# A change to a kernel

A Trainium2 kernel in raw Bass. Each change is traced through the code before it is run; then its result is given, and at the end why.

## The inputs

From the reference program:

~~~python
D_MODEL = 1024
BATCH = 1
SEQ = 512
DEPTH = 2
DEC_BATCH = 8
DEC_SEQ = 1
PAST_LEN = 256
PAGE_SIZE = 128
N_SSD_LAYERS = DEPTH // 2
N_ATTN_LAYERS = DEPTH - N_SSD_LAYERS
SSD_EXPAND = 2
SSD_D_INNER = SSD_EXPAND * D_MODEL
SSD_HEAD_DIM = 64
SSD_N_HEADS = SSD_D_INNER // SSD_HEAD_DIM
SSD_N_GROUPS = 4
SSD_HEADS_PER_GROUP = SSD_N_HEADS // SSD_N_GROUPS
SSD_D_STATE = 128
SSD_D_CONV = 4
SSD_CHUNK = 128
SSD_GN = SSD_N_GROUPS * SSD_D_STATE
SSD_CONV_DIM = SSD_D_INNER + 2 * SSD_GN
SSD_IN_DIM = SSD_D_INNER + SSD_CONV_DIM + SSD_N_HEADS
ATTN_N_HEADS = 8
ATTN_HEAD_DIM = D_MODEL // ATTN_N_HEADS // 2
ATTN_V_DIM = 2 * ATTN_HEAD_DIM
ATTN_QK_DIM = ATTN_N_HEADS * 2 * ATTN_HEAD_DIM
ATTN_VO_DIM = ATTN_N_HEADS * ATTN_V_DIM
ROT_DIM = ATTN_HEAD_DIM // 4
ROPE_THETA = 500000.0
Q_BLOCK = 128
D_FF = 4 * D_MODEL
RMS_EPS = 1e-6
kernel_name = 'yoco_mamba2_diffattn_decode_step'
~~~

The reference program's inputs, by name, type and shape:

~~~text
x_prompt: float32 [1, 512, 1024]
x_sample: float32 [8, 1, 1024]
state_ssm: float32 [1, 8, 32, 64, 128]
state_conv: float32 [1, 8, 3, 3072]
cache_k: float32 [20, 128, 8, 128]
cache_v: float32 [20, 128, 8, 128]
page_table: int32 [8, 2]
ssd_norm_pre: float32 [1, 1024]
ssd_norm_post: float32 [1, 1024]
ssd_w_in: float32 [1, 1024, 5152]
ssd_conv_w: float32 [1, 4, 3072]
ssd_conv_b: float32 [1, 3072]
ssd_dt_bias: float32 [1, 32]
ssd_a_log: float32 [1, 32]
ssd_d: float32 [1, 32]
ssd_gate_norm: float32 [1, 2048]
ssd_w_out: float32 [1, 2048, 1024]
mlp_norm_pre: float32 [2, 1024]
mlp_norm_post: float32 [2, 1024]
mlp_w_up: float32 [2, 1024, 4096]
mlp_w_down: float32 [2, 4096, 1024]
kv_norm: float32 [1024]
w_kv: float32 [1024, 2048]
attn_norm_pre: float32 [1, 1024]
attn_norm_post: float32 [1, 1024]
attn_w_q: float32 [1, 1024, 1024]
attn_lambda_q1: float32 [1, 64]
attn_lambda_k1: float32 [1, 64]
attn_lambda_q2: float32 [1, 64]
attn_lambda_k2: float32 [1, 64]
attn_subln: float32 [1, 128]
attn_w_o: float32 [1, 1024, 1024]
~~~

## The kernel

This version passes the check below. Parts that the changes do not touch are left out, as marked.

~~~python
import math
from contextlib import ExitStack
import concourse.bass as bass
from concourse import mybir
F32 = mybir.dt.float32
F32R = mybir.dt.float32r
I32 = mybir.dt.int32
ACT = mybir.ActivationFunctionType
ALU = mybir.AluOpType
AXX = mybir.AxisListType.X
P = 128
D = 1024
SEQ = 512
NB = 8
T = SEQ + NB
HALF = T // 2
KT = D // P
NH_SSD, NG, NCH = 32, 4, 4
NPAIR = NH_SSD // 2
HG = NH_SSD // NG
NCONV = 24
AH = 8
PAGES = 2
# ... lines 24 to 26 left out
QK_SCALE = 64.0 ** -0.5
# ... lines 28 to 35 left out
C_ID, C_ONE, C_UP, C_SL, C_MASK, C_PERM = range(6)
# ... lines 37 to 40 left out
BLOCK0, TILE0 = {}, {}
_b = _m = 0
for _n, _mt, _kb in GEMMS:
    BLOCK0[_n], TILE0[_n] = _b, _m
# ... lines 45 to 48 left out
RAW, SPL = 4, 2
def build(nc, wblk, wdt, x_t, pvec, consts, rope, ssm_in, conv_in, kcache, vcache, ptab,
# ... lines 51 to 55 left out
    def sem(name):
        return ctx.enter_context(nc.semaphore(name))
    O_H, O_A, O_HID, O_Y, O_F = 0, 16640, 49920, 116480, 149760
    O_RAW, O_SPL, O_SM = 166400, 182784, 199168
# ... lines 60 to 62 left out
    hH = at("hidH", [P, 16, T], O_HID, F32R)
    hL = at("hidL", [P, 16, T], O_HID + 33280, F32R)
# ... lines 65 to 70 left out
    cst = at("cst", [P, 6, P], O_SM)
# ... lines 72 to 77 left out
    misc = at("misc", [P, 160], o + 6240)
# ... lines 79 to 118 left out
    dex = at("dex", [P, 3, P], s0 + 9760)
# ... lines 120 to 127 left out
    kT = at("kT", [P, AH, T], O_Y)
    qT = at("qT", [P, AH, T], O_Y + 16640)
    vT = at("vT", [P, AH, T], O_F)
    vtok = at("vtok", [P, NCH, AH * P], O_HID + 16640)
    oT = at("oT", [P, AH, T], O_HID)
    ropt = at("ropt", [P, 2, T], O_HID + 49920)
    pr = at("probs", [P, 4, 2, SEQ], O_A + 16640)
    attT = at("attT", [P, 4, SEQ], O_HID + 54080)
    ktile = at("ktile", [P, 4, AH, P], O_A + 16640)
    vtile = at("vtile", [P, 4, AH, P], O_HID + 33280)
# ... lines 138 to 140 left out
    qz = at("qz", [P, AH, NB, 2], a0)
    kz = at("kz", [P, AH, NB, 2], a0 + 512)
    sT = at("sT", [P, PAGES, P], a0 + 1024)
    sE = at("sE", [P, 257], a0 + 2048)
    satt = at("satt", [P, PAGES, 64], a0 + 3104)
    snb = at("snb", [P, 64], a0 + 3616)
    cmb = at("cmb", [P, 64], a0 + 3872)
    ov = at("ov", [P, 64], a0 + 4128)
    osq = at("osq", [P, 2, T], a0 + 4416)
    orr = at("orr", [P, 2, T], a0 + 8576)
    onm = at("onm", [P, KT, T], O_F)
    GP = [ctx.enter_context(nc.psum_tensor(f"GP{i}", [P, 2, 512], F32)) for i in range(2)]
    WP = [ctx.enter_context(nc.psum_tensor(f"WP{i}", [P, 2, 512], F32)) for i in range(2)]
    G = [GP[i // 2][:, i % 2, :] for i in range(4)]
    W = [WP[i // 2][:, i % 2, :] for i in range(4)]
    def cc(i):
        return cst[:, i, :]
# ... lines 158 to 161 left out
    in_one, in_pv, in_par = sem("in_ones"), sem("in_params"), sem("in_consts")
    in_x = [sem(f"in_x{i}") for i in range(4)]
    raw_in = [sem(f"raw_in{i}") for i in range(RAW)]
    w_hi, w_lo = sem("w_hi"), sem("w_lo")
    blk = sem("blk_used")
    taken = sem("taken")
    mm0 = sem("x_sumsq")
    r0 = sem("r_first")
    dve, act = sem("dve_step"), sem("act_step")
    sq0, alo, ahi, hg_s = sem("sq0"), sem("a_lo"), sem("a_hi"), sem("x_gained")
    ax = [sem("x_even"), sem("x_odd")]
    wd_s, dt_mm, dt_u, dt_l, dt_s, dt_tr, dtx_mm, dtx_s, sda_s, adt_s, dex_mm, dex_s = (sem(n) for n in (
        "wdt_split", "dt_mm", "dt_u", "dt_ln", "dt_ready", "dt_transposed", "dt_spread", "dtx_ready", "sample_adt",
        "adt_ready", "decay_mm", "decay_ready"))
    xr_in, cv, sil = sem("xr_in"), sem("conv_done"), sem("silu_done")
    cs_in, scv, pss = sem("convstate_in"), sem("sample_conv"), sem("sample_silu")
    xz = sem("xr_zero")
    tr_mm, xd_s, xe_s, bt_mm, bt_s, st_mm, h_s, cb_mm, cb_s = (sem(n) for n in (
        "x_transposed", "xdt_ready", "xde_ready", "b_transposed", "btok_ready", "state_mm", "state_ready", "cb_mm", "cb_ready"))
    ua_s, sg_mm, sg_s, md_s, yd_mm, eb_s, yo_mm, y_s = (sem(n) for n in (
        "uadt_ready", "seg_mm", "seg_exp", "mdec_ready", "ydiag_mm", "e_ready", "yoff_mm", "y_ready"))
    hs_in = [sem("hs_in0"), sem("hs_in1")]
    hs_new, hx_s, bc_mm, bc_s, ys_s, sdx_s = sem("hs_new"), sem("hs_terms"), sem("bcast_mm"), sem("bcast_ready"), sem("ysample"), sem("sdx_ready")
    z_g, z_sq, z_gs = sem("z_gated"), sem("z_sq"), sem("z_sum")
    g_mm, g_r, g_hi, g_lo = sem("gn_mm"), sem("gn_r"), sem("gn_hi"), sem("gn_lo")
    g_n = [sem("gn_third_tiles"), sem("gn_other_tiles")]
    f_s, sqf, accf, ps_mm, rp_s = sem("f_ready"), sem("f_sq"), sem("f_acc"), sem("post_mm"), sem("post_r")
    h_n, sqh, pr_mm, r_s = sem("h_new"), sem("h_sq"), sem("pre_mm"), sem("pre_r")
    fr_s = sem("f_scaled")
    u_sq, u_hi, u_lo = sem("up_sq"), sem("up_hi"), sem("up_lo")
    qlo, qhi = sem("q_lo"), sem("q_hi")
    rp_in, rt_mm, kq_s = sem("rope_in"), sem("rot_mm"), sem("kq_ready")
    vt_mm, vk_s = sem("v_transposed"), sem("vtok_ready")
    sc_mm, mx_s, ex_s, att_s, at_mm, at_s, av_mm, o_s = (sem(n) for n in (
        "score_mm", "score_max", "probs_exp", "att_ready", "att_transposed", "attT_ready", "av_mm", "o_ready"))
    lm_s, lm_mm, lm_e, lm_r = sem("lam_prod"), sem("lam_mm"), sem("lam_exp"), sem("lam_ready")
    pt_in = sem("ptab_in")
    kp_in = [sem(f"kpage_in{i}") for i in range(4)]
    vp_in = [sem(f"vpage_in{i}") for i in range(4)]
    kz_s = sem("kz_ready")
# ... lines 202 to 209 stand in the diff
    class Own:
        def __init__(self, eng, s):
            self.eng, self.s, self.n = eng, s, 0
        def __call__(self, ins):
            self.n += 1
            ins.then_inc(self.s, 1)
            self.eng.wait_ge(self.s, self.n)
    def sub_norm(h, rsqrt):
        sc = nc.scalar
        sc.wait_ge(on_mm, h + 1)
        if h >= 2:
            sc.wait_ge(ox_s, h - 1)
        rsqrt(orr[:, h % 2, :], GP[h % 2], P, or_s)
# ... lines 223 to 226 left out
    def gate_sq(sc, m):
        sc.wait_ge(z_g, m + 1)
        if m % 4 == 0:
            sc.activation(gs[:, m // 4, :], yT[:, m, :], ACT.Square).then_inc(z_sq, 1)
        else:
            if gate_sums(m - 2) > 0:
                sc.wait_ge(z_gs, gate_sums(m - 2))
            sc.activation(zq[:, m % 2, :], yT[:, m, :], ACT.Square).then_inc(z_sq, 1)
# ... lines 235 to 241 left out
    deb = dex[:, 1, :].rearrange("p (c h) -> p c h", c=NCH)
    cdb = dex[:, 0, :].rearrange("p (c h) -> p c h", c=NCH)
    def hb(src, c, g):
        return src[:, c, g * HG:(g + 1) * HG].unsqueeze(2).broadcast_to([P, HG, 64])
# ... lines 246 to 248 left out
    def _(sp):
        sp.dma_start(cst[:, 0:2, :], consts[:, 0:2, :]).then_inc(in_one, 16)
# ... lines 251 to 255 left out
        sp.dma_start(cst[:, 2:6, :], consts[:, 2:6, :]).then_inc(in_par, 16)
# ... lines 257 to 261 left out
        def stream(a, b):
            with sp.Fori(a // RAW, b // RAW) as i:
                for s in range(RAW):
                    sp.wait_ge(w_lo, i * RAW + (s + 1 - RAW))
                    sp.dma_start(raw[:, s, :], wblk[bass.ds(i * RAW + s, 1), :, :].rearrange("o p n -> p (o n)")
                                 ).then_inc(raw_in[s], 16)
        zb, kb, ob = BLOCK0["z"] + RAW, BLOCK0["q"] + RAW, BLOCK0["o"] + RAW
        stream(RAW, zb)
        sp.wait_ge(cv, NCONV)
        sp.dma_start(pconv, pcv[:, :, :]).then_inc(st_out, 16)
        sp.wait_ge(taken, NCONV)
# ... lines 273 to 276 left out
        sp.wait_ge(y_s, NPAIR)
        sp.wait_ge(fin_out, 16 * NG)
        for m in range(2):
            sp.dma_start(hs[:, m, :, :], ssm_in[m, :, :, :]).then_inc(hs_in[m], 16)
        for m in range(NPAIR):
# ... lines 282 to 286 left out
            if m + 2 < NPAIR:
                sp.wait_ge(hs_out[m % 2], 16 * (m // 2 + 1))
                sp.wait_ge(ys_s, m + 1)
                sp.dma_start(hs[:, m % 2, :, :], ssm_in[m + 2, :, :, :]).then_inc(hs_in[m % 2], 16)
        stream(zb + NPAIR, kb)
        sp.wait_ge(blk, BLOCK0["q"])
# ... lines 293 to 298 left out
        vb = BLOCK0["v"]
        stream(kb, vb)
        sp.wait_ge(blk, BLOCK0["k"])
        for n in range(4):
            page(n, kcache, ktile, kp_in)
        for m in range(8 + RAW):
# ... lines 305 to 322 stand in the diff
            sp.dma_start(y_t[:, m, :], hT[:, m, :]).then_inc(y_out, 16)
        sp.wait_ge(st_out, 32)
        sp.wait_ge(fin_out, 16 * NG)
        for i in range(2):
            sp.wait_ge(hs_out[i], 16 * NPAIR // 2)
        sp.wait_ge(kv_out, 32)
        sp.wait_ge(y_out, 16 * KT)
    @block.gpsimd
    def _(pool):
        def split(i, s, first):
            d = s % SPL
            pool.wait_ge(raw_in[s], i * 16 + 16)
            if not (first and s < SPL):
                pool.wait_ge(blk, i * RAW + (s + 1 - SPL))
            pool.tensor_tensor(wH[:, d, :].rearrange("p (k n) -> p k n", k=8),
                               raw[:, s, :].rearrange("p (k n) -> p k n", k=8),
                               cst[:, C_ONE:C_ONE + 1, :].broadcast_to([P, 8, P]), ALU.mult).then_inc(w_hi, 1)
# ... lines 340 to 342 left out
        def stream(a, b):
            while a < b and (a % RAW or a == 0 or b - a < RAW):
                n = min(RAW, b) if a == 0 else 1
                for j in range(n):
                    split((a + j) // RAW, (a + j) % RAW, a == 0)
                a += n
            m = (b - a) // RAW
            if m > 1:
                with pool.Fori(a // RAW, a // RAW + m) as i:
                    for s in range(RAW):
                        split(i, s, False)
                a += m * RAW
            for j in range(a, b):
                split(j // RAW, j % RAW, False)
# ... lines 357 to 360 left out
        stream(0, SPL)
# ... lines 362 to 365 left out
        stream(SPL, BLOCK0["z"] + SPL)
        def masked_adt(k):
            if k >= 2:
                pool.wait_ge(sg_mm, k - 1)
            for dst, src in ((uH, adH), (uL, adL)):
                pool.tensor_tensor(dst[:, k % 2, :].rearrange("p (c l) -> p c l", c=NCH),
                                   cst[:, C_UP:C_UP + 1, :].broadcast_to([P, NCH, P]),
                                   src[:, :].bitcast(F32).rearrange("p (c h) -> p c h", c=NCH)[:, :, k:k + 1]
                                   .broadcast_to([P, NCH, P]), ALU.mult).then_inc(ua_s, 1)
# ... lines 375 to 385 left out
        at_ = BLOCK0["z"] + SPL
        stream(at_, BLOCK0["out"] + SPL)
        at_ = BLOCK0["out"] + SPL
        for q in range(NPAIR):
            if q % 3:
                pool.wait_ge(g_r, q // 4 + 1)
                pool.tensor_tensor(yT[:, q, :], yT[:, q, :], rg[:, q // 4, :], ALU.mult).then_inc(g_n[1], 1)
        for p, nxt in enumerate(("up0a", "q", "up1a")):
# ... lines 394 to 399 stand in the diff
    def _(pe):
        def three(out, lh, ll, rh, rl, first, last):
            pe.matmul(out, lh, rh, start=first, stop=False)
            pe.matmul(out, lh, rl, start=False, stop=False)
            return pe.matmul(out, ll, rh, start=False, stop=last)
        def tile(name, m, b, inH, inL, wait_taken, each_k=None):
            nk = BLOCKS[name]
            par = m[1]
            if wait_taken:
                pe.wait_ge(taken, m[0] - 1)
            for kb in range(nk):
                d = (b[1] + kb) % SPL
                pe.wait_ge(w_lo, b[0] + kb + 1)
                for k in range(8):
                    if each_k is not None:
                        each_k(kb * 8 + k)
                    for h in range(2):
                        o_ = G[2 * par + h][:, 0:HALF]
                        lh, ll = wH[:, d, k * P:(k + 1) * P], wL[:, d, k * P:(k + 1) * P]
                        kk = kb * 8 + k
# ... lines 420 to 433 stand in the diff
            if a == 0:
                one(0, each_k)
                one(1)
                a = 2
            with pe.Fori(a // 2, e // 2) as i:
                for u in range(2):
                    tile(name, (i * 2 + (m0 + u), (m0 + u) % 2), (i * (2 * nk) + (b0 + u * nk), b0 + u * nk),
                         inH, inL, True)
        pe.wait_ge(in_one, 16)
        for t in range(KT):
            pe.wait_ge(sq0, t + 1)
            for h in range(2):
                ins = pe.matmul(W[h][:, 0:HALF], cc(C_ONE), sq8[:, t, HV[h]], start=t == 0, stop=t == KT - 1)
        ins.then_inc(mm0, 1)
        gemm("xbc", aH, aL, each_k=lambda k: pe.wait_ge(alo, k + 1), tiles=(0, 4))
# ... lines 449 to 454 left out
        gemm("xbc", aH, aL, tiles=(4, 10))
        pe.wait_ge(dt_s, 1)
        for c in range(NCH):
            ins = pe.transpose(W[0][:, c * 32:c * 32 + 32], dts[:, c * P:(c + 1) * P], cst[0:32, C_ID, 0:32])
        ins.then_inc(dt_tr, 1)
        for h in range(NH_SSD):
            e, q = 64 * (h % 2), h // 2
            ins = pe.matmul(W[1][e:e + 64, q * NB:q * NB + NB], cst[0:32, C_ID, h:h + 1].broadcast_to([32, 64]),
                            dts[:, SEQ:T], start=True, stop=True)
        ins.then_inc(dtx_mm, 1)
        gemm("xbc", aH, aL, tiles=(10, 14))
        pe.wait_ge(adt_s, 1)
        pe.matmul(W[3][:, 0:P], cc(C_ONE), adt[:, :], start=True, stop=True)
        pe.matmul(W[3][:, P:2 * P], cc(C_SL), adt[:, :], start=True, stop=True).then_inc(dex_mm, 1)
        gemm("xbc", aH, aL, tiles=(14, 24))
# ... lines 470 to 487 left out
        for g in range(NG):
# ... lines 489 to 513 left out
            for c in range(NCH):
# ... lines 515 to 517 left out
                pe.matmul(G[2 + c % 2][:, :], btok[:, c, :], xde[:, c, :], start=True, stop=True).then_inc(st_mm, 1)
# ... lines 519 to 537 left out
        def z_after(m):
            if m % 4 == 0:
                g = m // 4
                if g == 0:
                    pe.wait_ge(y_s, NPAIR)
# ... lines 543 to 553 left out
        def group_sum(g):
# ... lines 555 to 557 left out
            elif g >= 2:
                pe.wait_ge(g_r, g - 1)
            for h in range(2):
                ins = pe.matmul(W[2 * (g % 2) + h][:, 0:HALF], cc(C_ONE), gs[:, g, HV[h]], start=True, stop=True)
# ... lines 562 to 568 left out
        gemm("z", aH, aL, after=z_next)
        for g in range(2, NG):
            group_sum(g)
        gemm("out", hH, hL, each_k=lambda k: pe.wait_ge(g_lo, k + 1))
        def post_sum(p):
            pe.wait_ge(accf, 8 * p + 8)
            for h in range(2):
                ins = pe.matmul(W[h][:, 0:HALF], cc(C_ONE), acc[:, HV[h]], start=True, stop=True)
            ins.then_inc(ps_mm, 1)
        def next_k(p):
            def each(k):
                pe.wait_ge(sqh, 8 * p + k + 1)
                for h in range(2):
                    ins = pe.matmul(W[2 + h][:, 0:HALF], cc(C_ONE), sqt[:, k % 2, HV[h]], start=k == 0, stop=k == 7)
# ... lines 583 to 585 left out
        def mlp(l):
            for v, s in enumerate("ab"):
                gemm(f"up{l}{s}", aH, aL, each_k=next_k(2 * l) if v == 0 else None)
                gemm(f"down{l}{s}", hH, hL, each_k=lambda k: pe.wait_ge(u_lo, 32 * l + 16 * v + k + 1))
        post_sum(0)
        mlp(0)
        post_sum(1)
        def rotate(n):
            src = qT if n < 8 else kT
            pe.wait_ge(taken, TILE0["q"] + (n // 8 + 1) * 8)
            if n:
                pe.wait_ge(kq_s, n)
# ... lines 598 to 612 stand in the diff
        pe.matmul(W[3][:, 0:2], cc(C_ONE), misc[:, 0:2], start=True, stop=True).then_inc(lm_mm, 1)
# ... lines 614 to 643 stand in the diff
                ins = pe.matmul(G[2 * (n % 2) + j][:, 0:w], qT[64 * j:64 * j + 64, h, i * P:(i + 1) * P],
                                kT[64 * j:64 * j + 64, h, 0:w], start=True, stop=True)
            ins.then_inc(sc_mm, 1)
        def turn(n):
            pe.wait_ge(att_s, n + 1)
            if n >= 2:
                pe.wait_ge(at_s, n - 1)
            for kb in range(n % NCH + 1):
                ins = pe.transpose(W[n % 2][:, kb * P:(kb + 1) * P], pr[:, n % 4, 0, kb * P:(kb + 1) * P], cc(C_ID))
            ins.then_inc(at_mm, 1)
# ... lines 654 to 686 stand in the diff
                ins = pe.matmul(GP[h % 2][:, v, 0:HALF], cc(C_ONE), osq[:, h % 2, HV[v]], start=True, stop=True)
            ins.then_inc(on_mm, 1)
        gemm("o", aH, aL, each_k=lambda k: pe.wait_ge(olo, k + 1))
        post_sum(2)
        mlp(1)
        post_sum(3)
    @block.scalar
    def _(sc):
        own = Own(sc, act)
        A = sc.activation
        def rsqrt(dst, banks, n, signal):
            own(A(dst.rearrange("p (v t) -> p v t", v=2), banks[:, :, 0:HALF], ACT.Ln, scale=1.0 / n,
                  bias=misc[:, 8:9]))
            A(dst, dst, ACT.Exp, scale=-0.5).then_inc(signal, 1)
        LN_EXP = "natural_log_exp_and_others"
        sc.preload_act_table_set(LN_EXP)
        for t in range(KT):
            sc.wait_ge(in_x[t // 2], 16)
            A(sq8[:, t, :], hT[:, t, :], ACT.Square).then_inc(sq0, 1)
        sc.wait_ge(mm0, 1)
        sc.wait_ge(wd_s, 1)
        rsqrt(rpre[:, :], WP[0], D, r0)
        for t in range(KT):
            sc.wait_ge(ax[t % 2], t // 2 + 1)
            A(aH[:, t, :], sq8[:, t, :], ACT.Copy).then_inc(ahi, 1)
        A(ea[:, :], pv[:, PV["a_log"][0]:PV["a_col"][1]], ACT.Exp)
# ... lines 713 to 717 left out
        for m in range(NCONV):
            sc.wait_ge(blk, m + 1)
# ... lines 720 to 722 left out
            A(xr[:, m % 2, 3:3 + HALF], G[g][:, 0:HALF], ACT.Copy).then_inc(xr_in, 1)
            A(xr[:, m % 2, 3 + HALF:3 + SEQ], G[g + 1][:, 0:SEQ - HALF], ACT.Copy).then_inc(xr_in, 1)
            A(xs4[:, m, :, 3], G[g + 1][:, SEQ - HALF:HALF], ACT.Copy).then_inc(taken, 1)
            if m:
                silu_tile(m - 1)
            if m == 6:
# ... lines 729 to 731 left out
                own(A(dtl[:, :], dtl[:, :], ACT.Exp, scale=-1.0))
                A(dtl[:, :], dtl[:, :], ACT.Ln, bias=misc[0:32, 9:10]).then_inc(dt_l, 1)
            elif m == 12:
                sc.wait_ge(dtx_mm, 1)
                A(dtx[:, :, :].rearrange("p q b -> p (q b)"), W[1][:, 0:P], ACT.Copy).then_inc(dtx_s, 1)
            elif m == 16:
                sc.wait_ge(dex_mm, 1)
                sc.wait_ge(sda_s, 1)
                A(dex[:, 0:2, :].rearrange("p q b -> p (q b)"), W[3][:, 0:2 * P], ACT.Exp)
                A(dex[:, 2, :], dex[:, 2, :], ACT.Exp).then_inc(dex_s, 1)
        silu_tile(NCONV - 1)
        sc.preload_act_table_set(LN_EXP)
        for g in range(NG):
            sc.wait_ge(bt_mm, g + 1)
            A(btok[:, :, :].rearrange("p c n -> p (c n)"), W[2][:, :], ACT.Copy).then_inc(bt_s, 1)
            for q in range(4):
                n = 4 * g + q
                for k in range(2 * n, 2 * n + 2):
# ... lines 750 to 752 left out
                    A(dec[:, k % 4, :], W[k % 2][:, :], ACT.Exp).then_inc(sg_s, 1)
                if n >= 2:
                    sc.wait_ge(y_s, n - 1)
                A(ebc[:, n % 2, :], W[2 + n % 2][:, :], ACT.Exp).then_inc(eb_s, 1)
# ... lines 757 to 759 left out
        def rows(dst, j, g):
            for hf in range(2):
                A(dst[:, 4 * hf:4 * hf + 4, :].rearrange("p b n -> p (b n)"), W[2 * j + hf][:, :],
                  ACT.Copy).then_inc(bc_s, 1)
        for m in range(NPAIR):
            if m % 4 == 0:
# ... lines 766 to 769 left out
                else:
                    sc.wait_ge(y_s, NPAIR)
                    sc.wait_ge(fin_out, 16 * NG)
                    sc.wait_ge(sdx_s, 1)
                rows(bbc, 0, g)
                sc.wait_ge(bc_s, 4 * g + 2)
            if m >= 2:
                sc.wait_ge(hs_new, m - 1)
# ... lines 778 to 784 stand in the diff
            if m % 4 == 0:
                if g:
                    sc.wait_ge(ys_s, m)
                rows(cbc, 1, g)
            sc.wait_ge(blk, BLOCK0["z"] + m + 1)
            if m >= 2:
                sc.wait_ge(z_g, m - 1)
            gb = 2 * ((TILE0["z"] + m) % 2)
            A(zs[:, m % 2, HV[0]], G[gb][:, 0:HALF], ACT.Silu)
# ... lines 794 to 802 stand in the diff
            s_, n = gn_place(q)
            sc.wait_ge(s_, n)
            if q == 0:
                for i in range(2):
                    sc.wait_ge(hs_out[i], 16 * NPAIR // 2)
                sc.wait_ge(st_out, 32)
                sc.wait_ge(g_mm, NG)
                sc.wait_ge(ys_s, NPAIR)
            A(hH[:, q, :], yT[:, q, :], ACT.Copy, scale=pc("gate", q)).then_inc(g_hi, 1)
        def boundary(p, gpre, own_f):
            for m in range(KT):
                if own_f:
                    nm = {0: "out", 2: "o"}[p]
                    gb = 2 * ((TILE0[nm] + m) % 2)
                    sc.wait_ge(blk, BLOCK0[nm] + BLOCKS[nm] * (m + 1))
                    A(fT[:, m, HV[0]], G[gb][:, 0:HALF], ACT.Copy)
                    A(fT[:, m, HV[1]], G[gb + 1][:, 0:HALF], ACT.Copy).then_inc(taken, 1)
                    sc.wait_ge(taken, TILE0[nm] + m + 1)
# ... lines 821 to 824 left out
                A(sqt[:, m % 2, :], fT[:, m, :], ACT.Square).then_inc(sqf, 1)
            sc.wait_ge(ps_mm, p + 1)
            rsqrt(rpost[:, :], WP[0], D, rp_s)
            if p == 3:
                return
            for m in range(KT):
                sc.wait_ge(h_n, 8 * p + m + 1)
                A(aH[:, m, :], hT[:, m, :], ACT.Copy, scale=pc(gpre, m)).then_inc(ahi, 1)
                if m >= 2:
                    sc.wait_ge(pr_mm, 8 * p + m - 1)
                A(sqt[:, m % 2, :], hT[:, m, :], ACT.Square).then_inc(sqh, 1)
            if p == 1:
                for m in range(KT):
                    A(hH[:, m, :], hT[:, m, :], ACT.Copy, scale=pc("kv", m)).then_inc(qhi, 1)
            sc.wait_ge(pr_mm, 8 * p + 8)
            rsqrt(rpre[:, :], WP[1], D, r_s)
        def mlp(l):
            for v, s in enumerate("ab"):
                name = f"up{l}{s}"
                for m in range(16):
                    n = 32 * l + 16 * v + m
                    gb = 2 * ((TILE0[name] + m) % 2)
                    sc.wait_ge(blk, BLOCK0[name] + m + 1)
                    if n >= 2:
                        sc.wait_ge(u_sq, n - 1)
                    sc.wait_ge(taken, TILE0[name] + m)
                    A(rel[:, m % 2, HV[0]], G[gb][:, 0:HALF], ACT.Relu)
                    A(rel[:, m % 2, HV[1]], G[gb + 1][:, 0:HALF], ACT.Relu).then_inc(taken, 1)
# ... lines 853 to 855 left out
        def hidden_hi(n, m):
            sc.wait_ge(u_sq, n + 1)
            A(hH[:, m, :], rsq[:, m % 2, :], ACT.Copy).then_inc(u_hi, 1)
# ... lines 859 to 861 left out
        for n in range(16):
            nm, dst = ("q", qT) if n < 8 else ("k", kT)
            if n == 8:
                sc.wait_ge(lm_mm, 1)
                A(misc[:, 2:4], W[3][:, 0:2], ACT.Exp).then_inc(lm_e, 1)
            m = n % 8
            gb = 2 * ((TILE0[nm] + m) % 2)
# ... lines 869 to 916 stand in the diff
                sc.wait_ge(or_s, AH)
                sc.wait_ge(ox_s, AH)
            A(aH[:, h, :], onm[:, h, :], ACT.Copy).then_inc(ohi, 1)
        boundary(2, "mlp_pre1", True)
        mlp(1)
        boundary(3, None, False)
    @block.vector
    def _(v):
        own = Own(v, dve)
        TT, STT, TS = v.tensor_tensor, v.scalar_tensor_tensor, v.tensor_scalar
        own(v.memset(misc[:, 8:9], EPS))
        own(v.memset(misc[:, 9:10], 1.0))
        v.wait_ge(in_pv, 16)
        for t in range(KT):
            v.wait_ge(in_x[t // 2], 16)
            TS(fT[:, t, :], hT[:, t, :], pc("ssd_pre", t), None, ALU.mult).then_inc(hg_s, 1)
# ... lines 933 to 951 left out
        own(v.tensor_copy(slr[:, :], cc(C_SL)))
        own(v.tensor_copy(hmr[:, 64:128], cst[:, C_ONE, 0:64]))
        own(v.tensor_copy(hmr[:, 0:64], cst[:, C_MASK, 0:1].broadcast_to([P, 64])))
        own(v.tensor_copy(hmr[:, 128:192], cst[:, C_MASK, 0:1].broadcast_to([P, 64])))
        for m in range(NCONV):
            if m == 5:
                v.wait_ge(dt_mm, 1)
                TT(dtu[:, :].rearrange("p (v t) -> p v t", v=2), WP[1][0:32, :, 0:HALF],
                   pv[0:32, PV["dt_bias"][0]:PV["dt_bias"][1]].unsqueeze(1).broadcast_to([32, 2, HALF]), ALU.add
                   ).then_inc(dt_u, 1)
            elif m == 7:
# ... lines 963 to 971 left out
            elif m == 14:
                v.wait_ge(dtx_s, 1)
                STT(dex[:, 2, :].rearrange("p (q b) -> p q b", q=NPAIR), dtx[:, :, :], -1.0,
                    ea[:, 32:48].unsqueeze(2).broadcast_to([P, NPAIR, NB]), ALU.mult, ALU.mult).then_inc(sda_s, 1)
# ... lines 976 to 985 left out
        def sample_conv():
            v.wait_ge(cs_in, 16)
            v.wait_ge(taken, NCONV)
# ... lines 989 to 993 left out
            TT(xsc[:, :, :], xsc[:, :, :], pc("conv_b", 0, 24).unsqueeze(2).broadcast_to([P, NCONV, NB]), ALU.add
               ).then_inc(scv, 1)
        def ssd_out(n):
            v.wait_ge(eb_s, n + 1)
            v.wait_ge(yo_mm, n + 1)
            own(TT(ebc[:, n % 2, P:SEQ], G[2 + n % 2][:, P:SEQ], ebc[:, n % 2, P:SEQ], ALU.mult))
            own(STT(yT[:, n, 0:SEQ], yT[:, n, 0:SEQ], pc("d", n), G[n % 2][:, :], ALU.mult, ALU.add))
            TT(yT[:, n, P:SEQ], yT[:, n, P:SEQ], ebc[:, n % 2, P:SEQ], ALU.add).then_inc(y_s, 1)
        for g in range(NG):
# ... lines 1003 to 1008 left out
            TT(cbm[:, :, :], W[3][:, :].rearrange("p (c l) -> p c l", c=NCH),
               cst[:, C_UP:C_UP + 1, :].broadcast_to([P, NCH, P]), ALU.mult).then_inc(cb_s, 1)
# ... lines 1011 to 1016 left out
            for c in range(NCH):
                v.wait_ge(st_mm, g * NCH + c + 1)
                if c == 0:
                    v.tensor_copy(hst[:, 0, :], G[2][:, :]).then_inc(h_s, 1)
                else:
                    v.wait_ge(h_s, g * NCH + c)
                    own(TT(r8(hst[:, c, :]), r8(hst[:, c - 1, :]), hb(cdb, c, g), ALU.mult))
                    TT(hst[:, c, :], hst[:, c, :], G[2 + c % 2][:, :], ALU.add).then_inc(h_s, 1)
# ... lines 1025 to 1031 left out
                    ssd_out(n - 1)
            if g == 1:
                sample_conv()
            ssd_out(4 * g + 3)
        v.wait_ge(pss, 1)
        TT(sdx[:, :, :], yT[:, :, SEQ:T], dtx[:, :, :], ALU.mult).then_inc(sdx_s, 1)
# ... lines 1038 to 1043 stand in the diff
            v.wait_ge(bc_s, 4 * g + 4)
            own(TT(hc[:, :, :], x, cbc[:, :, :], ALU.mult))
            v.tensor_reduce(yss[:, m, :], hc[:, :, :], AXX, ALU.add).then_inc(ys_s, 1)
            v.wait_ge(ys_s, m + 1)
            own(STT(yT[:, m, SEQ:T], yT[:, m, SEQ:T], pc("d", m), yss[:, m, :], ALU.mult, ALU.add))
            v.wait_ge(taken, TILE0["z"] + m + 1)
# ... lines 1050 to 1052 left out
        gate_sum(v, own, NPAIR - 1)
        def gate_lo(q):
            v.wait_ge(g_hi, q + 1)
            STT(hL[:, q, :], yT[:, q, :], pc("gate", q), hH[:, q, :].bitcast(F32), ALU.mult, ALU.subtract
                ).then_inc(g_lo, 1)
        for q in range(0, NPAIR, 3):
# ... lines 1059 to 1062 left out
        gate_lo(NPAIR - 1)
# ... lines 1064 to 1070 left out
        def boundary(p, gpost, gpre, own_f):
# ... lines 1072 to 1085 left out
            if p == 1:
                for m in range(KT):
                    v.wait_ge(qhi, m + 1)
                    STT(hL[:, m, :], hT[:, m, :], pc("kv", m), hH[:, m, :].bitcast(F32), ALU.mult,
                        ALU.subtract).then_inc(qlo, 1)
        def mlp(l):
            v.wait_ge(r_s, 2 * l + 1)
            own(TT(r2[:, :], rpre[:, :], rpre[:, :], ALU.mult))
            def hidden_lo(n, m):
                v.wait_ge(u_hi, n + 1)
                TT(hL[:, m, :], rsq[:, m % 2, :], hH[:, m, :].bitcast(F32), ALU.subtract).then_inc(u_lo, 1)
            p = 1 + 2 * l
            for w, s in enumerate("ab"):
                for m in range(16):
                    n = 32 * l + 16 * w + m
                    v.wait_ge(taken, TILE0[f"up{l}{s}"] + m + 1)
# ... lines 1102 to 1109 left out
                for m in range(KT):
                    gb = 2 * ((TILE0[name] + m) % 2)
                    v.wait_ge(blk, BLOCK0[name] + 2 * (m + 1))
                    v.wait_ge(taken, TILE0[name] + m)
                    if s == "a":
                        own(v.tensor_copy(fT[:, m, HV[0]], G[gb][:, 0:HALF]))
                        v.tensor_copy(fT[:, m, HV[1]], G[gb + 1][:, 0:HALF]).then_inc(taken, 1)
                        v.wait_ge(taken, TILE0[name] + m + 1)
                    else:
                        own(TT(fT[:, m, HV[0]], fT[:, m, HV[0]], G[gb][:, 0:HALF], ALU.add))
                        TT(fT[:, m, HV[1]], fT[:, m, HV[1]], G[gb + 1][:, 0:HALF], ALU.add).then_inc(taken, 1)
                        v.wait_ge(taken, TILE0[name] + m + 1)
# ... lines 1122 to 1129 left out
        v.memset(misc[:, 0:2], 0.0).then_inc(lm_r, 1)
        v.wait_ge(lm_r, 1)
        lam = PV["lam"][0]
        for j in range(2):
            ins = TT(misc[:, j:j + 1], pv[:, lam + 2 * j:lam + 2 * j + 1], pv[:, lam + 2 * j + 1:lam + 2 * j + 2],
# ... lines 1135 to 1140 left out
        def rope_tile(n):
            x = (qT if n < 8 else kT)[:, n % 8, :]
# ... lines 1143 to 1146 left out
            TT(x, rt1[:, :], rt2[:, :], ALU.add).then_inc(kq_s, 1)
            v.wait_ge(kq_s, n + 1)
        for n in range(AH):
            rope_tile(n)
        for j in range(2):
            ins = TS(qz[:, :, :, j], qT[:, :, SEQ:T], pc("jsel", j), None, ALU.mult)
            own(ins) if j == 0 else ins.then_inc(qz_s, 1)
        v.wait_ge(lm_e, 1)
        own(v.memset(misc[:, 4:5], 1.0))
        own(TT(misc[:, 5:6], misc[:, 3:4], misc[:, 2:3], ALU.subtract))
        own(TS(misc[:, 5:6], misc[:, 5:6], -LAM_INIT, None, ALU.add))
        for m in range(AH):
            v.wait_ge(blk, BLOCK0["v"] + m + 1)
            v.wait_ge(taken, TILE0["v"] + m)
            TT(vT[:, m, :].rearrange("p (v t) -> p v t", v=2), GP[(TILE0["v"] + m) % 2][:, :, 0:HALF],
               rpre[:, :].rearrange("p (v t) -> p v t", v=2), ALU.mult).then_inc(taken, 1)
            rope_tile(8 + m)
        v.wait_ge(qz_s, 1)
        for j in range(2):
            TT(kz[:, :, :, j], qz[:, :, :, j], kT[:, :, SEQ:T], ALU.mult).then_inc(kz_s, 1)
        v.wait_ge(s2_mm, 1)
        own(v.tensor_reduce(misc[:, 40:41], W[3][:, 0:257], AXX, ALU.max))
        TS(misc[:, 41:42], misc[:, 40:41], -QK_SCALE, None, ALU.mult).then_inc(s2_s, 1)
        v.wait_ge(sx_s, 1)
        own(v.reciprocal(misc[:, 43:44], misc[:, 42:43]))
        own(STT(misc[:, 44:45], pc("rowj", 1), misc[:, 5:6], pc("rowj", 0), ALU.mult, ALU.add))
        TS(cmb[:, :], pc("pairsel", 0, 64), misc[:, 44:45], misc[:, 43:44], ALU.mult, ALU.mult).then_inc(cm_s, 1)
        def maxima(n):
            i, w, g = n % NCH, (n % NCH + 1) * P, GP[n % 2]
            v.wait_ge(sc_mm, n + 1)
            own(TT(g[:, :, i * P:w], g[:, :, i * P:w], cst[:, C_MASK:C_MASK + 1, :].broadcast_to([P, 2, P]), ALU.add))
# ... lines 1178 to 1202 stand in the diff
        own(TT(ov[:, :], ov[:, :], W[3][:, 0:64], ALU.add))
# ... lines 1204 to 1212 stand in the diff
            TT(aL[:, h, :], onm[:, h, :], aH[:, h, :].bitcast(F32), ALU.subtract).then_inc(olo, 1)
        boundary(2, "attn_post", "mlp_pre1", True)
        mlp(1)
        boundary(3, "mlp_post1", None, False)
    ctx.close()
def kernel(**inputs):
# ... lines 1219 to 1282 left out
    ins = {"wblk": wblk, "wdt": wdt, "x_t": x_t, "pvec": pvec, "consts": consts, "rope": rope, "ssm_in": ssm_in,
           "conv_in": conv_in, "kcache": kcache, "vcache": vcache, "ptab": f["page_table"].reshape(1, -1)}
# ... lines 1285 to 1287 left out
    ins = {k: np.ascontiguousarray(a) for k, a in ins.items()}
# ... lines 1289 to 1305 left out
~~~

## The check

Each version is built for the chip and then run in the instruction-level simulator with its race detector on. The run must end, and the outputs must be finite and agree with the reference within bounds. A version can fail by a data race, a semaphore race, a deadlock, NaN or inf, wrong values, a read of memory that it has not written, or a refusal by the build. The simulator fills memory that was never written with NaN and refuses most reads of bytes that still belong to an earlier tile. The race detector takes semaphore waits and drains, with what follows from them, as order. Queue order serves between TensorE's matmuls and transposes, except in the row-tile case below; on another engine it does not order a compute instruction's write after an earlier compute instruction's read, whatever the distance. It also counts as data races, when nothing orders them, two engines on one PSUM bank and 32-partition quadrant, reads included; two matmuls from different row tiles of one tiling mode into one bank and quadrant; and two Pool instructions in which different Q7 cores both read or both write the same 16 partitions, the cores being counted from each operand's start partition. A wait on an engine's compute instruction covers its earlier compute instructions. Most reads of SBUF or PSUM bytes last written under another tensor's name are refused, padding included.

## Change 1, to the kernel above

~~~diff
--- before.py
+++ after.py
@@ -202,8 +202,9 @@
     qz_s, ss_mm, st_s, s2_mm, s2_s, sx_s, cm_s, sa_mm, sa_s, sv_mm, os_s = (sem(n) for n in (
         "qz_ready", "page_scores", "sT_ready", "score_rows", "row_max", "row_exp", "comb_ready", "satt_mm",
         "satt_ready", "page_av", "o_sample"))
-    oq_s, on_mm, or_s, ox_s, ohi, olo = (sem(n) for n in (
-        "o_sq", "o_mm", "o_r", "o_normed", "o_hi", "o_lo"))
+    on_mm, or_s, ox_s, ohi, olo, cf_s, p1_s = (sem(n) for n in (
+        "o_mm", "o_r", "o_normed", "o_hi", "o_lo", "coefs_ready", "map1_scaled"))
+    oq = [sem("o_sq_even"), sem("o_sq_odd")]
     st_out, fin_out, kv_out, y_out = sem("conv_rows_out"), sem("final_state_out"), sem("kv_out"), sem("y_out")
     hs_out = [sem("hs_out0"), sem("hs_out1")]
     block = ctx.enter_context(nc.Block())
@@ -305,18 +306,21 @@
             b = vb + m
             sp.wait_ge(w_lo, b + 1 - RAW)
             sp.dma_start(raw[:, b % RAW, :], wblk[b, :, :]).then_inc(raw_in[b % RAW], 16)
-            for n in range(4 + 2 * (m - 3), 6 + 2 * (m - 3)):
+            for n in range(4 + 2 * (m - 4), 6 + 2 * (m - 4)):
                 if 4 <= n < NB * PAGES:
                     sp.wait_ge(ss_mm, n - 3)
                     page(n, kcache, ktile, kp_in)
-        sp.wait_ge(kq_s, 16)
-        sp.dma_start(kt_out, kT[:, :, :]).then_inc(kv_out, 16)
-        sp.wait_ge(taken, TILE0["v"] + AH)
-        sp.dma_start(vt_out, vT[:, :, :]).then_inc(kv_out, 16)
+        sp.wait_ge(blk, BLOCK0["o"])
         for n in range(NB * PAGES):
             if n >= 4:
                 sp.wait_ge(sv_mm, n - 3)
             page(n, vcache, vtile, vp_in)
+            if n == 3:
+                sp.wait_ge(kq_s, 16)
+                sp.dma_start(kt_out, kT[:, :, :]).then_inc(kv_out, 16)
+            elif n == 7:
+                sp.wait_ge(taken, TILE0["v"] + AH)
+                sp.dma_start(vt_out, vT[:, :, :]).then_inc(kv_out, 16)
         stream(ob, NBLK)
         for m in range(KT):
             sp.wait_ge(h_n, 24 + m + 1)
@@ -394,6 +398,15 @@
             stream(at_, BLOCK0[nxt] + SPL)
             at_ = BLOCK0[nxt] + SPL
             scale_output(p)
+            if p == 1:
+                stream(at_, BLOCK0["o"] + SPL)
+                at_ = BLOCK0["o"] + SPL
+                pool.wait_ge(o_s, AH * NCH)
+                pool.wait_ge(os_s, 1)
+                for h in range(1, AH, 2):
+                    if h >= 2:
+                        pool.wait_ge(on_mm, h - 1)
+                    pool.tensor_tensor(osq[:, 1, :], oT[:, h, :], oT[:, h, :], ALU.mult).then_inc(oq[1], 1)
         stream(at_, NBLK)
         scale_output(3)
     @block.tensor
@@ -420,14 +433,14 @@
                         ins = three(o_, lh, ll, inH[:, kk, HV[h]], inL[:, kk, HV[h]],
                                     kb == 0 and k == 0, kb == nk - 1 and k == 7)
                 ins.then_inc(blk, 1)
-        def gemm(name, inH, inL, after=None, each_k=None, tiles=None):
+        def gemm(name, inH, inL, after=None, each_k=None, tiles=None, inside=None):
             n = dict((a, b) for a, b, _ in GEMMS)[name]
             nk, m0, b0 = BLOCKS[name], TILE0[name], BLOCK0[name]
             def one(m, hook=None):
                 tile(name, (m0 + m, (m0 + m) % 2), (b0 + m * nk, b0 + m * nk), inH, inL, m0 + m >= 2, hook)
             if after is not None:
                 for m in range(n):
-                    one(m, each_k if m == 0 else None)
+                    one(m, each_k if m == 0 else inside and (lambda k, m=m: inside(m, k)))
                     after(m)
                 return
             a, e = tiles or (0, n)
@@ -598,15 +611,27 @@
             for h in range(2):
                 ins = pe.matmul(W[h][:, 0:HALF], cc(C_PERM), src[:, n % 8, HV[h]], start=True, stop=True)
             ins.then_inc(rt_mm, 1)
-        def page_scores(b):
-            pe.wait_ge(qz_s, 1)
-            for pg in range(PAGES):
-                n = PAGES * b + pg
+        def page_scores(b, k):
+            if b == k == 0:
+                pe.wait_ge(qz_s, 1)
+            pg = k // 4
+            n = PAGES * b + pg
+            if k % 4 == 0:
                 pe.wait_ge(kp_in[n % 4], 16 * (n // 4 + 1))
-                for h in range(AH):
-                    c = pg * P + (h * NB + b) * 2
-                    ins = pe.matmul(W[2][:, c:c + 2], ktile[:, n % 4, h, :], qz[:, h, b, :], start=True, stop=True)
+            for h in (2 * k % AH, 2 * k % AH + 1):
+                c = pg * P + (h * NB + b) * 2
+                ins = pe.matmul(W[2][:, c:c + 2], ktile[:, n % 4, h, :], qz[:, h, b, :], start=True, stop=True)
+            if k % 4 == 3:
                 ins.then_inc(ss_mm, 1)
+        def v_transpose(h):
+            pe.wait_ge(taken, TILE0["v"] + h + 1)
+            if h:
+                pe.wait_ge(vk_s, h)
+            else:
+                pe.wait_ge(lm_e, 1)
+            for c in range(NCH):
+                ins = pe.transpose(W[3][:, c * P:(c + 1) * P], vT[:, h, c * P:(c + 1) * P], cc(C_ID))
+            ins.then_inc(vt_mm, 1)
         gemm("q", aH, aL, each_k=next_k(1))
         pe.wait_ge(r_s, 2)
         pe.wait_ge(lm_s, 1)
@@ -614,30 +639,15 @@
         gemm("k", hH, hL, after=rotate, each_k=lambda k: pe.wait_ge(qlo, k + 1))
         def v_after(m):
             rotate(8 + m)
-            page_scores(m)
-        gemm("v", hH, hL, after=v_after)
-        pe.wait_ge(st_s, 1)
-        pe.wait_ge(lm_e, 1)
-        pe.wait_ge(kz_s, 2)
-        for pg in range(PAGES):
-            pe.transpose(W[3][:, pg * P:(pg + 1) * P], sT[:, pg, :], cc(C_ID))
-        pe.matmul(W[3][:, 256:257], kz[:, :, :, :].rearrange("p h b j -> p (h b j)"), cst[:, C_ONE, 0:1],
-                  start=True, stop=True).then_inc(s2_mm, 1)
-        for h in range(AH):
-            pe.wait_ge(taken, TILE0["v"] + AH)
-            if h >= 2:
-                pe.wait_ge(vk_s, h - 1)
-            for c in range(NCH):
-                ins = pe.transpose(W[h % 2][:, c * P:(c + 1) * P], vT[:, h, c * P:(c + 1) * P], cc(C_ID))
-            ins.then_inc(vt_mm, 1)
-        pe.wait_ge(cm_s, 1)
-        for pg in range(PAGES):
-            pe.matmul(W[2][:, pg * 64:(pg + 1) * 64], sE[:, pg * P:(pg + 1) * P], cmb[:, :], start=True, stop=True)
-        pe.matmul(W[2][:, 128:192], sE[:, 256:257].broadcast_to([P, P]), cmb[:, :], start=True, stop=True
-                  ).then_inc(sa_mm, 1)
+            if m:
+                v_transpose(m - 1)
+        gemm("v", hH, hL, after=v_after, each_k=lambda k: page_scores(0, k), inside=page_scores)
+        v_transpose(AH - 1)
         def scores(n):
             h, i = divmod(n, NCH)
             w = (i + 1) * P
+            if i == 0:
+                pe.wait_ge(kq_s, AH + h + 1)
             if n >= 2:
                 pe.wait_ge(ex_s, 2 * (n - 1))
             for j in range(2):
@@ -654,33 +664,57 @@
         def values(n):
             h, i = divmod(n, NCH)
             pe.wait_ge(at_s, n + 1)
-            if n:
-                pe.wait_ge(o_s, n)
+            if n >= 2:
+                pe.wait_ge(o_s, n - 1)
             for kb in range(i + 1):
-                ins = pe.matmul(W[2][:, 0:P], vtok[:, kb, h * P:(h + 1) * P], attT[:, n % 4, kb * P:(kb + 1) * P],
+                ins = pe.matmul(W[2][:, n % 2 * P:n % 2 * P + P], vtok[:, kb, h * P:(h + 1) * P], attT[:, n % 4, kb * P:(kb + 1) * P],
                                 start=kb == 0, stop=kb == i)
             ins.then_inc(av_mm, 1)
-        def page_values(n):
-            b, pg = divmod(n, PAGES)
-            pe.wait_ge(vp_in[n % 4], 16 * (n // 4 + 1))
-            for h in range(AH):
-                c = h * NB + b
-                ins = pe.matmul(W[3][:, pg * 64 + c:pg * 64 + c + 1], vtile[:, n % 4, h, :], satt[:, pg, c:c + 1],
-                                start=True, stop=True)
-            ins.then_inc(sv_mm, 1)
+        def page_value(n):
+            p, h = divmod(n, AH)
+            b, pg = divmod(p, PAGES)
+            if n == 0:
+                pe.wait_ge(sa_s, 1)
+            if h == 0:
+                pe.wait_ge(vp_in[p % 4], 16 * (p // 4 + 1))
+            c = h * NB + b
+            ins = pe.matmul(W[3][:, pg * 64 + c:pg * 64 + c + 1], vtile[:, p % 4, h, :], satt[:, pg, c:c + 1],
+                            start=True, stop=True)
+            if h == AH - 1:
+                ins.then_inc(sv_mm, 1)
+        scores(0)
+        scores(1)
+        pe.wait_ge(st_s, 1)
+        pe.wait_ge(kz_s, 2)
         pe.wait_ge(vk_s, AH)
-        pe.wait_ge(sa_s, 1)
-        for n in range(AH * NCH + 3):
-            if n < AH * NCH:
+        for pg in range(PAGES):
+            pe.transpose(W[3][:, pg * P:(pg + 1) * P], sT[:, pg, :], cc(C_ID))
+        pe.matmul(W[3][:, 256:257], kz[:, :, :, :].rearrange("p h b j -> p (h b j)"), cst[:, C_ONE, 0:1],
+                  start=True, stop=True).then_inc(s2_mm, 1)
+        for n in range(AH * NCH + 4):
+            if 2 <= n < AH * NCH:
                 scores(n)
-            if 2 <= n < AH * NCH + 2:
-                turn(n - 2)
-            if n >= 3:
-                values(n - 3)
-            if n % 2 and n // 2 < NB * PAGES:
-                page_values(n // 2)
+            if n == 1:
+                pe.wait_ge(cm_s, 1)
+                for pg in range(PAGES):
+                    pe.matmul(W[3][:, 256 + pg * 64:320 + pg * 64], sE[:, pg * P:(pg + 1) * P], cmb[:, :],
+                              start=True, stop=True)
+                pe.matmul(W[3][:, 384:448], sE[:, 256:257].broadcast_to([P, P]), cmb[:, :], start=True, stop=True
+                          ).then_inc(sa_mm, 1)
+            q = 4 * (n - 2) if 2 <= n < AH * NCH + 2 else None
+            if q is not None:
+                page_value(q)
+            if 3 <= n < AH * NCH + 3:
+                turn(n - 3)
+            if q is not None:
+                page_value(q + 1)
+                page_value(q + 2)
+            if n >= 4:
+                values(n - 4)
+            if q is not None:
+                page_value(q + 3)
         for h in range(AH):
-            pe.wait_ge(oq_s, h + 1)
+            pe.wait_ge(oq[h % 2], h // 2 + 1)
             if h >= 2:
                 pe.wait_ge(or_s, h - 1)
             for v in range(2):
@@ -778,7 +812,7 @@
             sc.wait_ge(hs_in[m % 2], 16 * (m // 2 + 1))
             for b in range(NB):
                 A(ht[:, m % 2, b, :], bbc[:, b, :], ACT.Copy, scale=sdx[:, m, b:b + 1])
-            for b in range(NB):
+            for b in range(NB // 2):
                 ins = A(hs[:, m % 2, b, :], hs[:, m % 2, b, :], ACT.Copy,
                         scale=dex[:, 2, m * NB + b:m * NB + b + 1])
             ins.then_inc(hx_s, 1)
@@ -794,9 +828,10 @@
             A(zs[:, m % 2, HV[1]], G[gb + 1][:, 0:HALF], ACT.Silu).then_inc(taken, 1)
             if m:
                 gate_sq(sc, m - 1)
-        gate_sq(sc, NPAIR - 1)
         sc.preload_act_table_set(LN_EXP)
         for g in range(NG):
+            if g == 2:
+                gate_sq(sc, NPAIR - 1)
             sc.wait_ge(g_mm, g + 1)
             rsqrt(rg[:, g, :], WP[g % 2], 512, g_r)
         for q in range(NPAIR):
@@ -869,48 +904,56 @@
             sc.wait_ge(blk, BLOCK0[nm] + m + 1)
             A(dst[:, m, HV[0]], G[gb][:, 0:HALF], ACT.Copy)
             A(dst[:, m, HV[1]], G[gb + 1][:, 0:HALF], ACT.Copy).then_inc(taken, 1)
+        def vtok_copy(h):
+            sc.wait_ge(vt_mm, h + 1)
+            A(vtok[:, :, h * P:(h + 1) * P], W[3][:, :].rearrange("p (c n) -> p c n", c=NCH), ACT.Copy
+              ).then_inc(vk_s, 1)
+        for h in range(AH - 1):
+            vtok_copy(h)
         sc.wait_ge(ss_mm, NB * PAGES)
         A(sT[:, :, :].rearrange("p g c -> p (g c)"), W[2][:, 0:2 * P], ACT.Copy).then_inc(st_s, 1)
-        def vtok_copy(h):
-            sc.wait_ge(vt_mm, h + 1)
-            A(vtok[:, :, h * P:(h + 1) * P], W[h % 2][:, :].rearrange("p (c n) -> p c n", c=NCH), ACT.Copy
-              ).then_inc(vk_s, 1)
-        for h in range(2):
-            vtok_copy(h)
+        vtok_copy(AH - 1)
         sc.wait_ge(s2_s, 1)
         A(sE[:, :], W[3][:, 0:257], ACT.Exp, scale=QK_SCALE, bias=misc[:, 41:42], accum_out=misc[:, 42:43]
           ).then_inc(sx_s, 1)
-        for h in range(2, AH):
-            vtok_copy(h)
-        sc.wait_ge(sa_mm, 1)
-        A(satt[:, :, :].rearrange("p g c -> p (g c)"), W[2][:, 0:128], ACT.Copy)
-        A(snb[:, :], W[2][:, 128:192], ACT.Copy).then_inc(sa_s, 1)
+        def exps(n):
+            w = (n % NCH + 1) * P
+            sc.wait_ge(mx_s, n + 1)
+            if n >= 4:
+                sc.wait_ge(at_mm, n - 3)
+            for j in range(2):
+                A(pr[:, n % 4, j, 0:w], G[2 * (n % 2) + j][:, 0:w], ACT.Exp, scale=QK_SCALE,
+                  bias=misc[:, 20 + 2 * (n % 2) + j:21 + 2 * (n % 2) + j],
+                  accum_out=misc[:, 30 + 2 * (n % 2) + j:31 + 2 * (n % 2) + j]).then_inc(ex_s, 1)
+        def second_map(n):
+            w, c = (n % NCH + 1) * P, 34 + 2 * (n % 2)
+            sc.wait_ge(cf_s, n + 1)
+            A(pr[:, n % 4, 1, 0:w], pr[:, n % 4, 1, 0:w], ACT.Copy, scale=misc[:, c + 1:c + 2]).then_inc(p1_s, 1)
         def attT_copy(n):
             w = (n % NCH + 1) * P
             sc.wait_ge(at_mm, n + 1)
             if n >= 4:
                 sc.wait_ge(av_mm, n - 3)
             A(attT[:, n % 4, 0:w], W[n % 2][:, 0:w], ACT.Copy).then_inc(at_s, 1)
-        for n in range(AH * NCH + 2):
+        def take_o(n):
+            h, i = divmod(n, NCH)
+            sc.wait_ge(av_mm, n + 1)
+            A(oT[:, h, i * P:(i + 1) * P], W[2][:, n % 2 * P:n % 2 * P + P], ACT.Copy).then_inc(o_s, 1)
+        for n in range(AH * NCH + 5):
             if n < AH * NCH:
-                w = (n % NCH + 1) * P
-                sc.wait_ge(mx_s, n + 1)
-                if n >= 4:
-                    sc.wait_ge(at_mm, n - 3)
-                for j in range(2):
-                    A(pr[:, n % 4, j, 0:w], G[2 * (n % 2) + j][:, 0:w], ACT.Exp, scale=QK_SCALE,
-                      bias=misc[:, 20 + 2 * (n % 2) + j:21 + 2 * (n % 2) + j],
-                      accum_out=misc[:, 30 + 2 * (n % 2) + j:31 + 2 * (n % 2) + j]).then_inc(ex_s, 1)
-            if n >= 2:
-                attT_copy(n - 2)
-        sc.wait_ge(os_s, 1)
+                exps(n)
+            if n == 1:
+                sc.wait_ge(sa_mm, 1)
+                A(satt[:, :, :].rearrange("p g c -> p (g c)"), W[3][:, 256:384], ACT.Copy)
+                A(snb[:, :], W[3][:, 384:448], ACT.Copy).then_inc(sa_s, 1)
+            if n >= 5:
+                take_o(n - 5)
+            if 1 <= n <= AH * NCH:
+                second_map(n - 1)
+            if 3 <= n < AH * NCH + 3:
+                attT_copy(n - 3)
         for h in range(AH):
-            if h >= 2:
-                sc.wait_ge(on_mm, h - 1)
-            A(osq[:, h % 2, :], oT[:, h, :], ACT.Square).then_inc(oq_s, 1)
-            if h:
-                sub_norm(h - 1, rsqrt)
-        sub_norm(AH - 1, rsqrt)
+            sub_norm(h, rsqrt)
         for h in range(AH):
             sc.wait_ge(ox_s, h + 1)
             if h == 0:
@@ -1038,6 +1081,9 @@
         for m in range(NPAIR):
             g = m // 4
             x = hs[:, m % 2, :, :]
+            v.wait_ge(hs_in[m % 2], 16 * (m // 2 + 1))
+            own(TT(x[:, 4:8, :], x[:, 4:8, :], dex[:, 2, m * NB + 4:m * NB + 8].unsqueeze(2).broadcast_to([P, 4, P]),
+                   ALU.mult))
             v.wait_ge(hx_s, m + 1)
             TT(x, x, ht[:, m % 2, :, :], ALU.add).then_inc(hs_new, 1)
             v.wait_ge(hs_new, m + 1)
@@ -1178,25 +1224,23 @@
             own(v.tensor_reduce(misc[:, 24 + 2 * (n % 2):26 + 2 * (n % 2)], g[:, :, 0:w], AXX, ALU.max))
             TS(misc[:, 20 + 2 * (n % 2):22 + 2 * (n % 2)], misc[:, 24 + 2 * (n % 2):26 + 2 * (n % 2)], -QK_SCALE, None,
                ALU.mult).then_inc(mx_s, 1)
+        def coefs(n):
+            c = 34 + 2 * (n % 2)
+            v.wait_ge(ex_s, 2 * n + 2)
+            own(v.reciprocal(misc[:, c:c + 2], misc[:, c - 4:c - 2]))
+            TT(misc[:, c:c + 2], misc[:, c:c + 2], misc[:, 4:6], ALU.mult).then_inc(cf_s, 1)
         def combine(n):
             w, c = (n % NCH + 1) * P, 34 + 2 * (n % 2)
-            v.wait_ge(ex_s, 2 * n + 2)
-            own(v.reciprocal(misc[:, c:c + 2], misc[:, c - 4:c - 2]))
-            own(TT(misc[:, c:c + 2], misc[:, c:c + 2], misc[:, 4:6], ALU.mult))
-            own(TS(pr[:, n % 4, 1, 0:w], pr[:, n % 4, 1, 0:w], misc[:, c + 1:c + 2], None, ALU.mult))
+            v.wait_ge(p1_s, n + 1)
             STT(pr[:, n % 4, 0, 0:w], pr[:, n % 4, 0, 0:w], misc[:, c:c + 1], pr[:, n % 4, 1, 0:w],
                 ALU.mult, ALU.add).then_inc(att_s, 1)
-        def take_o(n):
-            h, i = divmod(n, NCH)
-            v.wait_ge(av_mm, n + 1)
-            v.tensor_copy(oT[:, h, i * P:(i + 1) * P], W[2][:, 0:P]).then_inc(o_s, 1)
-        for n in range(AH * NCH + 3):
+        for n in range(AH * NCH + 2):
             if n < AH * NCH:
                 maxima(n)
             if 1 <= n <= AH * NCH:
-                combine(n - 1)
-            if n >= 3:
-                take_o(n - 3)
+                coefs(n - 1)
+            if n >= 2:
+                combine(n - 2)
         v.wait_ge(sv_mm, NB * PAGES)
         own(TT(ov[:, :].rearrange("p (h b) -> p h b", h=AH), snb[:, :].rearrange("p (h b) -> p h b", h=AH),
                vT[:, :, SEQ:T], ALU.mult))
@@ -1204,9 +1248,18 @@
         TT(oT[:, :, SEQ:T], ov[:, :].rearrange("p (h b) -> p h b", h=AH),
            W[3][:, 64:128].rearrange("p (h b) -> p h b", h=AH), ALU.add).then_inc(os_s, 1)
         own(TS(misc[:, 46:47], pc("subln"), 1.0 - LAM_INIT, None, ALU.mult))
+        def square(h):
+            if h >= 2:
+                v.wait_ge(on_mm, h - 1)
+            TT(osq[:, 0, :], oT[:, h, :], oT[:, h, :], ALU.mult).then_inc(oq[0], 1)
+        v.wait_ge(o_s, AH * NCH)
+        v.wait_ge(os_s, 1)
+        square(0)
         v.wait_ge(kv_out, 32)
         for h in range(AH):
             v.wait_ge(or_s, h + 1)
+            if h % 2 == 0 and h + 2 < AH:
+                square(h + 2)
             STT(onm[:, h, :], oT[:, h, :], misc[:, 46:47], orr[:, h % 2, :], ALU.mult, ALU.mult).then_inc(ox_s, 1)
         for h in range(AH):
             v.wait_ge(ohi, h + 1)
~~~

### Trace

1. Diff, in order:
   - Semaphores: `oq_s` goes, and `cf_s`, `p1_s` and `oq[2]` arrive.
   - sp: K-page prefetch shifts by one trip, V pages wait on `blk`, and the kT/vT stores move among the pages.
   - pool: the weight stream is cut at `BLOCK0["o"] + SPL` and odd `osq[:, 1]` squares are added there.
   - pe: `gemm` gets `inside`, `page_scores` is spread over k, `v_transpose` goes to W[3], and the row matmuls go to W[3] columns 256:448.
   - pe: `values` alternates between two halves of W[2], `page_value` is split up, and `oq` is waited on.
   - act: `gate_sq(15)` is delayed, half of the hs scaling is dropped, and `vtok_copy`, `second_map` and `take_o` change or arrive.
   - dve: the other half of the hs scaling, `coefs`/`combine`, and even squares.

2. Prefetch of K pages. Trip m=4 issues pages 4 and 5, waiting `ss_mm` 1 and 2. Both come from v tile 0, k=3 and k=7, whose weight block vb is already loaded. Trip m=9 issues 14 and 15, waiting up to `ss_mm` 12, which is page 11 in tile 5; blocks through vb+9 are issued by then. m=10 yields n=16, which is filtered out. All 16 pages are covered and no cycle forms.

3. `page_scores(b, k)`: k=0..3 gives heads 0..7 of page 2b, and k=4..7 the same for page 2b+1. `ins` at k=3 and k=7 increments `ss_mm`, 16 in all. Tile 0 enters through `each_k`, tiles 1..7 through `inside` with m bound by default. The target is W[2], while the GEMM accumulates in G banks, so no group's bits are disturbed.

4. `v_transpose(h)` writes bank W[3]. h=0 waits `lm_e`, which covers the ACT read of `W[3][:, 0:2]`; later ones wait `vk_s` h, the copy of the previous head. The copies for heads 0..6 precede the `ss_mm` 16 wait, and head 7 follows `st_s`, so ACT and PE do not wait on each other. PE waits `vk_s` 8 before it overwrites W[3] with the sT transposes. Closed.

5. Rows in W[3]: `s2_mm` feeds DVE and then `sE` on ACT. The next PE write of W[3] waits `cm_s` 1, which DVE posts after `sx_s`. `page_value(0)` waits `sa_s`, posted after both ACT copies of columns 256:448. Since that is the first write after those reads, the bank is clear.

6. Scores: could `scores(0)` enter G too early? `v_transpose(7)` has waited `taken` for all v tiles. `kq_s` AH+h+1 covers kT of head h at i=0. `turn(0)` writes W[0] after `att_s` 1, which DVE posts after its last rope wait. Closed.

7. hs scaling: ACT scales samples 0..3 and DVE 4..7, disjoint free ranges in SBUF. DVE waits `hs_in` itself and `hx_s` before the whole-tile add. `gate_sq(15)` before rsqrt g=2 feeds only the fourth group; g=2 needs `g_mm` 3, so no cycle appears on the printed lines.

8. Now `values` and `take_o`. PE writes `W[2][:, n % 2 * P:n % 2 * P + P]` after `at_s` n+1 and, from n=2, `o_s` n-1. ACT reads `W[2][:, n % 2 * P:n % 2 * P + P]` after `av_mm` n+1. Halves 0:128 and 128:256 of fp32 are bytes 0..511 and 512..1023, while `W[2]` is `WP[1][:, 0, :]`, 512 fp32, exactly one 2 KiB bank. The halves separate addresses, not banks. The Trainium skill's PSUM page says that two engines on one bank and quadrant collide even at disjoint columns, a TensorE write against a ScalarE read included.

9. Does anything else order `values(1)` and `take_o(0)`? `take_o(0)` is in ACT trip 5. It follows `exps(5)`, which waits `mx_s` 6 and `at_mm` 2, and then waits `av_mm` 1, posted by `values(0)` in PE trip 4. `mx_s` 6 needs `scores(5)`, the head of PE trip 5. `values(1)` ends PE trip 5, and `take_o(0)` waits for none of it.

10. The other direction: `values(1)` waits `at_s` 2, from `attT_copy(1)` in ACT trip 4, before `take_o(0)`. It has no `o_s` wait at n=1. Its PE predecessors in trip 5 are `scores(5)`, waiting `ex_s` 8 (`exps(3)`); page values; and `turn(2)`, waiting `att_s` 3. `combine(2)` runs in DVE trip 4 after `p1_s` 3, from `second_map(2)` in ACT trip 3, and `turn(2)` has no `at_s` wait above 1. None reaches past `take_o(0)`. Neither order exists.

11. Middle trip n=16: `values(16)` waits `at_s` 17 (ACT trip 19) and `o_s` 15, i.e. `take_o(14)`, also in trip 19. `take_o(15)` sits in ACT trip 20 and waits `av_mm` 16, from `values(15)`. `values(16)` in PE trip 20 may run beside it. Last: `values(31)` waits `o_s` 30, `take_o(29)`, leaving `take_o(30)` unordered. The removed `o_s` n wait formerly closed every such pair.

12. Remaining places. `attT` slot n%4 waits `av_mm` n-3. `pr` slot n%4 waits `at_mm` n-3, after the last reader, `turn(n-4)`. `coefs(n)` overwrites misc 34+ of n-2: `combine(n-2)` is issued after `coefs(n-1)` and before `coefs(n)`, and `coefs(n)` writes after `ex_s` 2n+2. ACT's `second_map(n-2)` is covered through `p1_s` n-1. DVE's write-after-read of column c against `combine(n-2)` is covered by the intervening own waits on later instructions in `maxima`. `osq` slots wait `on_mm`, and Pool and DVE use separate slots and semaphores.

13. Forecast: synchronisation elsewhere holds on the printed lines, and the arithmetic looks unchanged. The unordered pair on bank W[2] between PE `values(n)` and ACT `take_o(n-1)` exists on every schedule, first at n=1, and the check counts a bank shared by two engines as a data race. That is expected to be the first failure.

Verdict before the run: it fails with a data race (chance of passing: 4 in 100).

### Result

The version failed with a data race.

~~~text
PsumBankConflict: PSUM bank conflict (core 0): Activation READ(WP1) and the earlier PE WRITE(WP1) both use PSUM bank 6, partitions 0-31, and nothing orders them: the earlier instruction is PE instruction #7773 and engine Activation is only synchronized with PE instructions through #7765.
Prior Instruction I-6922 :  PE Matmult out=[dt.float32@WP1_set+128:[[1024, 128], [1, 128]]] in=[dt.float32@attT_120_set+640:[[2048, 128], [1, 128]], dt.float32@vtok_116_set+1024:[[4096, 128], [1, 128]]] start_tensor_calc=False stop_tensor_calc=True tile_size=(128, 128) tile_position=(0, 0)  update:S[av_mm]++1
Current Instruction I-10249 : ACT Activation wait:S[av_mm]>=1 out=[dt.float32@oT_117_set:[[4160, 128], [1, 128]]] in=[dt.float32@WP1_set:[[1024, 128], [1, 128]], 0, 1, 0] func=ActivationFunctionType.Copy  update:S[o_ready]++1
~~~

## Trying a fix

Steps 8 to 10 found it: PE #7773 is `values(1)`, I-10249 `take_o(0)`, both in WP1's bank 6. Restore `o_s` n; no bank is spare. Step 12 also misses `coefs(31)`: trip 32 lacks `maxima`, so `combine(29)`'s read of misc 36 needs an `att_s` wait.

~~~diff
--- before.py
+++ after.py
@@ -665,6 +665,6 @@
             h, i = divmod(n, NCH)
             pe.wait_ge(at_s, n + 1)
-            if n >= 2:
-                pe.wait_ge(o_s, n - 1)
+            if n:
+                pe.wait_ge(o_s, n)
             for kb in range(i + 1):
                 ins = pe.matmul(W[2][:, n % 2 * P:n % 2 * P + P], vtok[:, kb, h * P:(h + 1) * P], attT[:, n % 4, kb * P:(kb + 1) * P],
@@ -1228,4 +1228,6 @@
             c = 34 + 2 * (n % 2)
             v.wait_ge(ex_s, 2 * n + 2)
+            if n >= 2:
+                v.wait_ge(att_s, n - 1)
             own(v.reciprocal(misc[:, c:c + 2], misc[:, c - 4:c - 2]))
             TT(misc[:, c:c + 2], misc[:, c:c + 2], misc[:, 4:6], ALU.mult).then_inc(cf_s, 1)
~~~

`values(n)` now follows `take_o(n-1)`, and `take_o(n)` already follows `values(n)`. The new wait closes no cycle: `take_o(n-1)` needs `scores(n+4)` and `turn(n)`, both issued by PE before `values(n)`. `coefs(n)` waits only for `combine(n-2)`, issued earlier on DVE. No semaphore count or space changes. The remaining risk is a later fault in the osq squares or the left-out lines, hidden until now; the printed waits there appear complete. Chance of passing: 86 in 100.

The patched version passed the check.

The run confirms that the two edits together pass; the patched version was not run on a chip. The wait for `o_s` n cures the reported race and gives up the overlap of `values(n)` with `take_o(n - 1)`, so the two column halves no longer buy anything. The `att_s` wait was not tested alone. It is needed only at n=31, and could also stand before `coefs(n - 1)` in DVE trip 32.

## Why change 1 failed

The rule is stated by the check and by the Trainium skill's PSUM page: two engines collide on one bank and quadrant even at disjoint columns. A chip overlapping them would be harmed too, with an error and wrong reads. Before change 1, `values(n)` waited for `o_s` n, with the read of W[2] on DVE, so that each read had ended before the next write.

The trace in hindsight. The forecast was right. Steps 8 to 10 decided it and name the reported pair exactly. Step 9's "`values(1)` ends PE trip 5" is slightly off: `page_value(q + 3)` follows it in that trip. This does not affect the argument, since `take_o(0)` waits for neither.

Step 12 is false at the last trip: "covered by the intervening own waits on later instructions in `maxima`". That holds through n=30. `coefs(31)` rewrites misc 36:38 with only `ex_s` 64 awaited, which does not imply `att_s` 30. Step 13's "synchronisation elsewhere holds" falls with it. The patched version closes this with `v.wait_ge(att_s, n - 1)`; the gap in the failing version was not run to a report.

Step 7's remark on g=2 rests partly on left-out PE lines.

To carry over. When a PSUM buffer is doubled and its wait loosened by one trip, check that the write of one slot and the other engine's read of the other slot, which may now overlap, do not share a bank and 32-partition quadrant. Column halves of one bank on the same partitions do share them. Where own waits of a neighbouring call protect a slot's reuse, also run the trips in which that call has stopped.
